# A change to a kernel

A Trainium2 kernel in raw Bass. Each change is traced through the code before it is run; then its result is given, and at the end why.

## The inputs

From the reference program:

~~~python
D_MODEL = 1024
BATCH = 1
SEQ = 256
DEPTH = 1
RET_HEADS = 4
RET_QK_DIM = 128
RET_V_DIM = 256
RET_CHUNK = 128
RET_QK_W = RET_HEADS * RET_QK_DIM
RET_V_W = RET_HEADS * RET_V_DIM
NA_HEADS = 8
NA_HEAD_DIM = 64
NA_W = NA_HEADS * NA_HEAD_DIM
GRID_W = 64
NA_WIN_ROWS = 8
NA_WIN_COLS = 16
NA_Q_BLOCK_COLS = 16
NA_K_BLOCK_COLS = 32
NA_REL_ROWS = 2 * NA_WIN_ROWS - 1
NA_REL_COLS = 2 * NA_WIN_COLS - 1
D_FF = 2816
RMS_EPS = 1e-6
ROPE_BASE = 10000.0
NEG_INF = -1e30
MIX_SPLITS = (RET_QK_W, RET_QK_W, RET_V_W, RET_V_W, NA_W, NA_W, NA_W, D_MODEL, D_MODEL)
MIX_IN_W = sum(MIX_SPLITS)
DEPTH_2 = 2
N_MIXERS = 2
N_A = (DEPTH_2 + 1) // 2
N_B = DEPTH_2 // 2
WIDTH = 3 * D_MODEL // 2
LRU_HEADS = 12
LRU_BLOCK = WIDTH // LRU_HEADS
CONV_A = 4
CONV_B = 3
LRU_C = 8.0
NORM_EPS = 1e-6
_drawn_inputs = setup_inputs
def setup_inputs(seed=0):
    out = dict(first_inputs(seed))
    for name, value in second_inputs(seed + 1).items():
        if name != "x":
            out[name + "_2"] = value
    return out
def setup_inputs(seed=0):
    import zlib
    import numpy as np
    out = dict(_drawn_inputs(seed))
    spreads = {}
    factors = {'na_rel_bias': 8.0,
     'ffn2_post_norm': 3.031,
     'norm_g_2': 3.491,
     'a_conv_b_2': 3.123,
     'a_gate_b_2': 8.0,
     'final_g_2': 2.836}
    for name, (base, spread) in spreads.items():
        noise = np.random.default_rng([zlib.crc32(name.encode()), seed]).standard_normal(out[name].shape)
        drawn = base * np.exp(spread * noise) if base else spread * noise
        out[name] = __import__('jax').numpy.asarray(drawn.astype(out[name].dtype))
    for name, factor in factors.items():
        out[name] = (out[name] * factor).astype(out[name].dtype)
    return out
~~~

## The kernel

This version passes the check below. Parts that the changes do not touch are left out, as marked.

~~~python
from contextlib import ExitStack
import numpy as np
import concourse.bass as bass
from concourse import mybir
F32 = mybir.dt.float32
F32R = mybir.dt.float32r
ALU = mybir.AluOpType
ACT = mybir.ActivationFunctionType
P = 128
S = 256
T = S // P
DM = 1024
KD = DM // P
FF = 2816
W2 = 1536
CH = W2 // P
RH, RQ, RV = 4, 128, 256
# ... lines 18 to 22 left out
BIG = 1e30
UNIT = 512
GROUP = 4 * UNIT
RING = 4
STAGES = [("f1_in", 22), ("f1_out", 11), ("mix_in", 26), ("na_out", 2), ("ret_out", 4), ("mix_out", 4),
          ("f2_in", 22), ("f2_out", 11), ("a_in", 12), ("a_out", 6), ("b_in", 24), ("b_out", 6)]
# ... lines 29 to 51 stand in the diff
                RELEASE.append(("acc", FIRST_ACC[_name] + (_g // 2 if _name.endswith("_in") else 0) + 1))
        else:
            RELEASE.append(("used", 1 + sum(kind == "used" for kind, _ in RELEASE)))
NORMS = [(0, False, 0.0, None), (1, True, 0.5, "f1_out"), (2, True, 1.0, "mix_out"), (3, True, 0.5, "f2_out"),
         (4, False, 1.0, "a_out"), (5, False, 1.0, "b_out")]
NEXT_GROUP = [FIRST_GROUP[name] for name in ("f1_in", "mix_in", "f2_in", "a_in", "b_in")] + [NG]
class Chain:
    def __init__(self, engine, semaphore):
        self.engine, self.semaphore, self.base, self.n = engine, semaphore, 0, 0
# ... lines 61 to 64 left out
def build(nc, weights, x_in, gains, ident_in, rot_in, colmask_in, dist_in, decay_in, lam_in, bias_in, gate_w_in,
          gate_b_in, conv_a_in, conv_ab_in, conv_b_in, out):
    with ExitStack() as ctx:
        base = nc.sbuf_base + (-nc.sbuf_base) % 32
        cursor = [base]
        def at(name, shape, dt, offset):
            return nc.alloc_sbuf_tensor_at(name, shape, dt, offset=offset)
# ... lines 72 to 77 left out
        def sem(name):
            return ctx.enter_context(nc.semaphore(name))
        raw = sb("raw", [P, RING, GROUP])
        w_hi = sb("w_hi", [P, RING, GROUP], F32R)
        w_lo = sb("w_lo", [P, RING, GROUP], F32R)
        xT_hi = sb("xT_hi", [P, KD, S], F32R)
        xT_lo = sb("xT_lo", [P, KD, S], F32R)
# ... lines 85 to 110 left out
        area = cursor[0]
        temp_at = nc.sbuf_usable_end - 4 * T * DM - 64
        temp_at = temp_at() if callable(temp_at) else temp_at
        temp_at -= temp_at % 32
        assert temp_at - area >= 67584, temp_at - area
        tmp = at("tmp", [P, T, DM], F32, temp_at)
        hT_hi = at("hT_hi", [P, FF // P, S], F32R, area)
# ... lines 118 to 123 stand in the diff
        yretT_hi = at("yretT_hi", [P, KD, S], F32R, area)
        yretT_lo = at("yretT_lo", [P, KD, S], F32R, area + 8192)
        rqT = at("rqT", [P, RH, S], F32, area + 16384)
        rkT = at("rkT", [P, RH, S], F32, area + 20480)
        m_ret = at("m_ret", [P, T, DM], F32, area + 16384)
        rv = at("rv", [P, T, RH * RV], F32, area + 24576)
        ynaT_hi = at("ynaT_hi", [P, NH // 2, S], F32R, area + 24576)
        ynaT_lo = at("ynaT_lo", [P, NH // 2, S], F32R, area + 28672)
# ... lines 132 to 156 left out
        acc = ctx.enter_context(nc.psum_tensor("acc", [P, T, 2, UNIT], F32))
        aux = ctx.enter_context(nc.psum_tensor("aux", [P, 4, UNIT], F32))
        landed = [sem(f"landed{i}") for i in range(RING)]
        half_landed, half_hi, half_lo = sem("half_landed"), sem("half_hi"), sem("half_lo")
        hi_done = sem("hi_done")
        lo_done = sem("lo_done")
        group_used = sem("group_used")
        acc_full = [sem(f"acc_full{t}") for t in range(T)]
# ... lines 165 to 170 stand in the diff
        consts_in = sem("consts_in")
        x_landed = [sem(f"x_landed{t}") for t in range(T)]
        ident_landed = sem("ident_landed")
        gain0_landed = sem("gain0_landed")
        gains_in = sem("gains_in")
# ... lines 176 to 203 left out
        ret_acc_full = sem("ret_acc_full")
# ... lines 205 to 217 left out
        def wait_acc_free(pe, t, n):
            a = ACC_ORDER[:n].count("A")
            v = n - a
            if a:
                pe.wait_ge(acc_free_act[t], a)
            if v:
# ... lines 224 to 229 stand in the diff
            sp.dma_start(x[:, 0, :], x_in[0:P, :]).then_inc(x_landed[0], 16)
            sp.dma_start(gain_pre[:], gains[0:1, :].partition_broadcast(P)).then_inc(gain0_landed, 16)
            for g in range(RING):
                if g == 0:
                    sp.dma_start(raw[:, 0, 0:GROUP // 2], weights[0][:, 0:GROUP // 2]).then_inc(half_landed, 16)
                    sp.dma_start(raw[:, 0, GROUP // 2:], weights[0][:, GROUP // 2:]).then_inc(landed[0], 16)
# ... lines 236 to 239 left out
            with sp.Fori(1, NG // RING) as lap:
                for s in range(RING):
                    sp.wait_ge(lo_done, lap * RING + (s + 1 - RING))
                    sp.dma_start(raw[:, s, :], weights[bass.ds(lap * RING + s, 1)].rearrange("a p n -> p (a n)"))\
                        .then_inc(landed[s], 16)
            for g in range(NG // RING * RING, NG):
                sp.wait_ge(lo_done, g + 1 - RING)
                sp.dma_start(raw[:, g % RING, :], weights[g]).then_inc(landed[g % RING], 16)
# ... lines 248 to 254 left out
        def _(pool):
# ... lines 256 to 264 left out
            for dst, src in ((colmask, colmask_in), (conv_a, conv_a_in), (conv_ab, conv_ab_in),
                             (conv_b, conv_b_in), (gate_b, gate_b_in), (rot, rot_in)):
                pool.dma_start(dst[:], src).then_inc(consts_in, 16)
# ... lines 268 to 283 left out
            pool.wait_ge(bank_full, FIRST_FILL["t1"] + 4)
# ... lines 285 to 301 left out
            for n in range(2 * T):
                t = n % T
                pool.wait_ge(acc_free_dve[t], ACC_ORDER[:FIRST_ACC["mix_in"] + 4 + n // T].count("V"))
# ... lines 305 to 319 left out
            def squares(m):
# ... lines 321 to 324 left out
                g.tensor_tensor(a_square[:], four, four, ALU.mult).then_inc(squares_ready, 1)
# ... lines 326 to 332 left out
            pool.wait_ge(lo_done, late)
            g.tensor_tensor(w_lo[:, late % RING], raw[:, late % RING], w_hi[:, late % RING].bitcast(F32), ALU.subtract)\
                .then_inc(lo_done, 1)
# ... lines 336 to 338 left out
        def _(act):
            a = nc.scalar
            step = Chain(act, act_step)
            split = [0]
            def round_group(g, slot=None, wait_used=True):
                slot = g % RING if slot is None else slot
                lap = g // RING if isinstance(g, int) else None
# ... lines 346 to 352 stand in the diff
                    round_group(split[0])
                    split[0] += 1
            def round_in_loop(base_group, i, i0, b, per=4):
                slot = (base_group + b) % RING
# ... lines 357 to 363 stand in the diff
                a.activation(dst, source if source is not None else aux[:, bank], ACT.Copy, scale=scale)\
                    .then_inc(bank_hi, 1)
            def norm(n, post, factor, stage_name):
                def root(t, which):
                    c = which * 2 + t
                    step(a.activation(tmp[:, t], acc[:, t] if which == 0 else x[:, t], ACT.Square,
                                      accum_out=sumsq[:, c:c + 1]))
                    a.activation(std[:, c:c + 1], sumsq[:, c:c + 1], ACT.Sqrt, bias=eps1[:], scale=1.0 / DM)\
                        .then_inc(post_std if which == 0 else pre_std, 1)
                def first(t):
                    if post:
                        act.wait_ge(acc_full[t], FIRST_ACC[stage_name] + 1)
                        root(t, 0)
                def second(t):
                    if post:
                        act.wait_ge(x_ready, 2 * (n - 1) + t + 1)
                    elif n:
                        act.wait_ge(acc_free_dve[t], ACC_ORDER[:FIRST_ACC[stage_name] + 1].count("V"))
# ... lines 382 to 391 left out
                if n == 0:
# ... lines 393 to 395 left out
                    a.activation(w_hi[:, 0, 0:GROUP // 2], raw[:, 0, 0:GROUP // 2], ACT.Copy).then_inc(half_hi, 1)
                    act.wait_ge(landed[0], 16)
                    a.activation(w_hi[:, 0, GROUP // 2:], raw[:, 0, GROUP // 2:], ACT.Copy).then_inc(hi_done, 1)
# ... lines 399 to 424 left out
            def swiglu(which, normed):
                st = f"{which}_in"
                g0, c0, f0 = FIRST_GROUP[st], FIRST_ACC[st], FIRST_FILL[st]
                prods0 = ACC_ORDER[:c0].count("V")
                def silu(j, par, t):
                    act.wait_ge(acc_full[t], c0 + 1 + j)
                    if not (isinstance(j, int) and j == 0 and prods0 == 0):
                        act.wait_ge(acc_free_dve[t], prods0 + j)
                    a.activation(silu_g[:, t], acc[:, t, par, 0:256], ACT.Silu).then_inc(gate_ready[t], 1)
                def hidden_hi(j, par):
# ... lines 435 to 446 stand in the diff
                    silu(0, 0, 1)
                    silu(1, 1, 0)
                else:
                    silu(0, 0, 0)
                    silu(1, 1, 0)
                    round_to(g0 + 5)
                    silu(0, 0, 1)
# ... lines 454 to 473 stand in the diff
                    act.wait_ge(pT_full, s - 1)
                a.activation(prob[:, s % 2], neg_s[:, s % 2], ACT.Exp, bias=neg_max[:, s:s + 1], scale=-1.0,
                             accum_out=prob_sum[:, s:s + 1]).then_inc(p_ready, 1)
            def ret_squares(h):
                act.wait_ge(bank_full, FIRST_FILL["rp"] + h + 1)
# ... lines 479 to 486 left out
            for c in range(13):
                for t in range(T):
# ... lines 489 to 492 left out
                    act.wait_ge(acc_full[t], c0 + c + 1)
                    if c < 2:
                        if c:
                            act.wait_ge(bank_full, FIRST_FILL["nq"] + t + 1)
# ... lines 497 to 502 left out
                    elif c in (7, 8):
                        i = a.activation(y_ret[:, t, (c - 7) * 512:(c - 6) * 512], source, ACT.Tanh, scale=0.5)
                        i.then_inc(gate_ready[t], 1)
                    elif c >= 9:
                        dst, col = (m_ret, c - 9) if c < 11 else (m_na, c - 11)
# ... lines 508 to 540 left out
            g0, c0, f0 = FIRST_GROUP["a_in"], FIRST_ACC["a_in"], FIRST_FILL["a_in"]
            def conv_start(f):
                act.wait_ge(bank_full, f0 + f + 1)
# ... lines 544 to 567 left out
            def stage_columns(c, t):
                act.wait_ge(acc_full[t], c0 + c + 1)
                if c:
                    act.wait_ge(bank_full, f0 + 2 * c)
                if c < 3:
                    act_frees(t, a.activation(a_stage[:, t], acc[:, t, c % 2], ACT.Copy))
                else:
                    a.activation(a_stage[:, t], acc[:, t, c % 2], ACT.Tanh, scale=0.5).then_inc(gate_ready[t], 1)
            def each(do, *numbers):
# ... lines 577 to 628 left out
            g0, c0, f0 = FIRST_GROUP["b_in"], FIRST_ACC["b_in"], FIRST_FILL["b_in"]
# ... lines 630 to 635 left out
            def b_hi(j, par):
                act.wait_ge(b_y_ready, 1 + j)
                dst = yT_hi[:, j, :] if isinstance(j, int) else yT_hi[:, bass.ds(j, 1), :].rearrange("p a q -> p (a q)")
# ... lines 639 to 662 left out
        def _(dve):
            v = nc.vector
            step = Chain(dve, dve_step)
            split = [0]
            def low_group(g, slot):
                dve.wait_ge(hi_done, g + 1)
                v.tensor_tensor(w_lo[:, slot], raw[:, slot], w_hi[:, slot].bitcast(F32), ALU.subtract)\
                    .then_inc(lo_done, 1)
            def low_to(n):
                while split[0] < min(n, NG):
                    low_group(split[0], split[0] % RING)
                    split[0] += 1
            def low_half(g, half):
# ... lines 676 to 683 left out
                if half:
                    i.then_inc(lo_done, 1)
# ... lines 686 to 688 left out
            def low_in_loop(base_group, i, i0, b, per=4):
                low_group(i * per + (base_group + b - i0 * per), (base_group + b) % RING)
            def take_lo(stage_name, q, dst, hi, source, scale=None):
# ... lines 692 to 696 left out
                i.then_inc(bank_free, 1)
            def norm(n, post, factor, stage_name):
                posts = {1: 0, 2: 1, 3: 2}
                after = NEXT_GROUP[n]
                for t in range(T):
                    if n:
                        if t == 0:
                            dve.wait_ge(gains_in, (32, 64, 96, 112, 128)[n - 1])
                        if post:
# ... lines 706 to 709 left out
                            i.then_inc(acc_free_dve[t], 1)
                            dve.wait_ge(acc_free_dve[t], ACC_ORDER[:FIRST_ACC[stage_name] + 1].count("V"))
                            v.scalar_tensor_tensor(x[:, t], tmp[:, t], factor, x[:, t], ALU.mult, ALU.add)\
                                .then_inc(x_ready, 1)
                        else:
                            dve.wait_ge(acc_full[t], FIRST_ACC[stage_name] + 1)
                            v.tensor_tensor(x[:, t], acc[:, t].rearrange("p h n -> p (h n)"), x[:, t], ALU.add)\
                                .then_inc(acc_free_dve[t], 1)
# ... lines 718 to 727 left out
                    for h in range(2):
                        part = slice(h * 512, (h + 1) * 512)
                        v.scalar_tensor_tensor(tmp[:, t, part], x[:, t, part], rstd[:, 2 + t:3 + t],
                                               gain_pre[:, part], ALU.mult, ALU.mult).then_inc(xn_ready, 1)
# ... lines 732 to 767 left out
            def swiglu(which):
                st = f"{which}_in"
                g0, f0, q0 = FIRST_GROUP[st], FIRST_FILL[st], FIRST_SPLIT[st]
                gate0 = {"f1": 0, "f2": GATES_F2}[which]
                def up(j, par, t):
                    dve.wait_ge(gate_ready[t], gate0 + 1 + j)
                    if not (isinstance(j, int) and j < 2):
                        dve.wait_ge(bank_full, f0 - 1 + j)
                    v.tensor_tensor(prod[:, par, t], acc[:, t, par, 256:512], silu_g[:, t], ALU.mult)\
                        .then_inc(acc_free_dve[t], 1)
                def hidden_lo(j, par):
                    chunks = slice(2 * j, 2 * j + 2) if isinstance(j, int) else bass.ds(2 * j, 2)
# ... lines 780 to 791 stand in the diff
                    up(0, 0, 1)
                    up(1, 1, 0)
                else:
                    up(0, 0, 0)
                    up(1, 1, 0)
                    low_to(g0 + 5)
                    up(0, 0, 1)
# ... lines 799 to 813 stand in the diff
            def copy_fill(name, n, copies):
                dve.wait_ge(bank_full, FIRST_FILL[name] + n + 1)
                for k, (dst, src) in enumerate(copies):
                    i = v.tensor_copy(dst, src)
                i.then_inc(bank_free, 1)
            def heads_of(bank):
                return aux[:, bank].rearrange("p (c q) -> p c q", c=4)
            def rotate(t, par, n):
                source = acc[:, t, par].rearrange("p (h s i) -> p h s i", h=RH, s=2)
                turned = rot_b[:, t].rearrange("p (h s i) -> p h s i", h=RH, s=2)
# ... lines 824 to 829 left out
                i.then_inc(acc_free_dve[t], 1)
            for c in range(13):
                for t in range(T):
# ... lines 833 to 849 left out
                    if slot == 5:
                        for tt in range(T):
                            copy_fill("nk", tt, [(nkT[:, :, tt * P:(tt + 1) * P], heads_of(tt))])
                    low_to(g0 + 2 * c + 4 + t)
                    if c in (3, 4):
                        dve.wait_ge(acc_full[t], c0 + c + 1)
                        if c == 3:
                            dve.wait_ge(bank_full, FIRST_FILL["nk"] + t + 1)
                        else:
# ... lines 859 to 865 stand in the diff
                        if c == 8 and t == 1:
                            for tt in range(T):
                                dve.wait_ge(acc_free_dve[tt], ACC_ORDER[:c0 + c + 1].count("V"))
                    if 8 <= slot < 12:
                        name, dst = ("rq", rqT) if slot < 10 else ("rk", rkT)
                        copy_fill(name, t, [(dst[:, :, t * P:(t + 1) * P], heads_of(0))])
                    if 12 <= slot < 16:
                        h = slot - 12
                        dve.wait_ge(bank_full, FIRST_FILL["rs"] + h + 1)
# ... lines 875 to 877 left out
                        v.scalar_tensor_tensor(flat, aux[:, 0], RQ ** -0.5, flat, ALU.mult, ALU.mult)\
                            .then_inc(bank_free, 1)
# ... lines 880 to 886 left out
                    if 0 <= s - 2 < 16:
# ... lines 888 to 892 left out
                        v.tensor_scalar(y_na[:, n // NH, h * ND:(h + 1) * ND], aux[:, 3, 0:ND],
                                        prob_rec[:, n:n + 1], None, ALU.mult).then_inc(o_taken, 1)
# ... lines 895 to 903 left out
                    if 18 <= slot < 22:
# ... lines 905 to 909 left out
                        i.then_inc(bank_free, 1)
                        if h == RH - 1:
                            dve.wait_ge(bank_free, FIRST_FILL["rp"] + RH)
# ... lines 913 to 924 left out
                    if slot in (24, 25):
                        tt = slot - 24
                        cols = slice(tt * P, (tt + 1) * P)
                        for h in range(2):
                            chunks = slice(4 * h, 4 * h + 4)
# ... lines 930 to 932 left out
            for t in range(T):
                dve.wait_ge(acc_full[t], FIRST_ACC["na_out"] + 1)
                dve.wait_ge(acc_free_act[t], ACC_ORDER[:FIRST_ACC["na_out"]].count("A"))
                v.scalar_tensor_tensor(m_na[:, t], m_na[:, t], 1.0, acc[:, t].rearrange("p h n -> p (h n)"),
                                       ALU.add, ALU.mult).then_inc(acc_free_dve[t], 1)
            for t in range(T):
                dve.wait_ge(acc_free_dve[t], ACC_ORDER[:FIRST_ACC["na_out"] + 1].count("V"))
                if t == 1:
                    low_to(FIRST_GROUP["mix_out"] + 2)
                dve.wait_ge(ret_acc_full, t + 1)
# ... lines 943 to 948 left out
                if t == 0:
                    low_to(FIRST_GROUP["mix_out"] + 1)
                else:
                    low_to(FIRST_GROUP["mix_out"] + 4)
                for h in range(2):
                    cols, chunks = slice(t * P, (t + 1) * P), slice(4 * h, 4 * h + 4)
                    take_lo("merged", 2 * t + h, xT_lo[:, chunks, cols], xT_hi[:, chunks, cols], heads_of(2 * t + h),
                            scale=0.5)
            norm(*NORMS[2])
# ... lines 958 to 964 stand in the diff
                    for k in range(2):
                        ch = 2 * f + k
                        i = v.scalar_tensor_tensor(u[:, ch, lag:], aux[:, f % 2, k * S:(k + 1) * S - lag],
                                                   conv_a[:, ch, 3 - lag:4 - lag], u[:, ch, lag:], ALU.mult, ALU.add)
                        if k == 1 and lag < 3:
                            step(i)
                i.then_inc(bank_free, 1)
            def rates(m):
                dve.wait_ge(squares_ready, m + 1)
                v.scalar_tensor_tensor(ri[:, 4 * m:4 * m + 4, 0], a_square[:], 1.0, ri[:, 4 * m:4 * m + 4, 0],
                                       ALU.add, ALU.mult).then_inc(v_ready, 1)
# ... lines 976 to 985 left out
            def gated(n):
                dve.wait_ge(bank_full, f0 + 6 + n + 1)
                if n >= 2:
                    dve.wait_ge(bank_free, f0 + 6 + n - 1)
# ... lines 990 to 997 left out
            def branch_gate(c, t):
                dve.wait_ge(gate_ready[t], gate0 + c - 2)
                v.scalar_tensor_tensor(a_stage[:, t], a_stage[:, t], 1.0, acc[:, t, c % 2], ALU.add, ALU.mult)\
                    .then_inc(acc_free_dve[t], 1)
# ... lines 1002 to 1036 left out
            gated(5)
            gated_lo(4)
            split[0] += 1
            dve.wait_ge(lo_done, split[0])
            gated_lo(5)
            low_to(FIRST_GROUP["a_out"] + 6)
# ... lines 1043 to 1049 stand in the diff
                    dve.wait_ge(bank_full, f0 - 1 + j)
                v.tensor_tensor(b_prod[:, par, t], acc[:, t, par, 0:2 * P], b_gate[:, t], ALU.mult)\
                    .then_inc(acc_free_dve[t], 1)
            def tap(j, k):
                if isinstance(j, int):
                    return conv_b[:, j, k:k + 1]
                return conv_b[:, bass.ds(j, 1), k:k + 1].rearrange("p a b -> p (a b)")
            def b_short_conv(j, par):
                dve.wait_ge(bank_full, f0 + 1 + j)
# ... lines 1059 to 1064 left out
                v.tensor_tensor(b_y[:, par], aux[:, par, 0:S], b_conv[:], ALU.mult).then_inc(b_y_ready, 1)
            def b_lo(j, par):
                dve.wait_ge(bank_hi, q0 + 1 + j)
                one = (slice(j, j + 1) if isinstance(j, int) else bass.ds(j, 1))
                v.tensor_tensor(yT_lo[:, one, :].rearrange("p a q -> p (a q)"), b_y[:, par],
                                yT_hi[:, one, :].rearrange("p a q -> p (a q)").bitcast(F32), ALU.subtract)\
                    .then_inc(bank_free, 1)
# ... lines 1072 to 1102 left out
        def _(pe):
# ... lines 1104 to 1110 left out
            def column_tile(g, slot0, par, t, before_half=None):
                for half in range(2):
                    if before_half:
                        before_half(half)
                    by_halves = isinstance(g, int) and g == 0 and t == 0 and half == 0
                    if by_halves:
                        pe.wait_ge(half_lo, 1)
                    elif t == 0:
                        pe.wait_ge(lo_done, g + (half + 1))
                    for unit in range(4):
                        if by_halves and unit == 2:
                            pe.wait_ge(lo_done, 1)
                        i = product(acc[:, t, par], xT_hi, xT_lo, 4 * half + unit, t, (slot0 + half) % RING, unit,
                                    half == 0 and unit == 0, half == 1 and unit == 3)
                    if t == 1 and half == 0:
                        i.then_inc(group_used, 1)
                i.then_inc(acc_full[t], 1)
            def wait_operand(fills):
                pe.wait_ge(bank_free, fills)
            def out_tile(st, n, t, hi, lo, chunks, target, done, between=None):
                g = FIRST_GROUP[st] + n
                if t == 0:
                    pe.wait_ge(lo_done, g + 1)
# ... lines 1134 to 1141 left out
                elif t == 1:
                    i.then_inc(group_used, 1)
            def acc_target(t, half):
                return acc[:, t, half]
            def norm_transposes(n):
                def run(t):
                    for h in range(2):
                        pe.wait_ge(xn_ready, 4 * n + 2 * t + h + 1)
                        if FIRST_FILL[f"t{n}"]:
                            pe.wait_ge(bank_free, FIRST_FILL[f"t{n}"])
                        for c in range(4):
                            i = m.transpose(aux[:, 2 * t + h, c * P:(c + 1) * P],
                                            tmp[:, t, (4 * h + c) * P:(4 * h + c + 1) * P], ident[:])
# ... lines 1155 to 1167 stand in the diff
                            end = norm if t == 1 and n == groups - 1 else None
                            out_tile(st, n, t, hi, lo, chunks, acc_target, lambda t: (acc_full[t], 1),
                                     (lambda: norm_transposes(norm)(0)) if end else None)
                    if block[0] == 0:
                        after_first()
            def first_columns(n, st):
                run = norm_transposes(n)
                g0 = FIRST_GROUP[st]
                def operand(t):
                    return lambda half: wait_operand(FIRST_FILL[f"t{n}"] + 2 * t + half + 1)
                if n == 0:
                    run(0)
                wait_acc_free(pe, 0, FIRST_ACC[st])
# ... lines 1181 to 1191 left out
                wait_acc_free(pe, 1, FIRST_ACC[st])
                column_tile(g0, g0 % RING, 0, 1, operand(1))
                column_tile(g0 + 2, (g0 + 2) % RING, 1, 1)
            def swiglu(which, n):
                st = f"{which}_in"
                g0, c0, f0 = FIRST_GROUP[st], FIRST_ACC[st], FIRST_FILL[st]
                prods0 = ACC_ORDER[:c0].count("V")
                n_act = ACC_ORDER[:c0].count("A")
                n_dve = c0 - n_act
                def hidden_transposes(j, par):
                    for t in range(T):
                        pe.wait_ge(acc_free_dve[t], prods0 + 1 + j)
                    pe.wait_ge(bank_free, f0 if isinstance(j, int) and j < 2 else f0 - 1 + j)
                    for c in range(2):
                        for t in range(T):
# ... lines 1207 to 1228 stand in the diff
            def transposes(bank, source, n_free):
                pe.wait_ge(bank_free, n_free)
                for c in range(4):
                    i = m.transpose(aux[:, bank, c * P:(c + 1) * P], source[:, c * P:(c + 1) * P], ident[:])
                i.then_inc(bank_full, 1)
            def scores(s):
# ... lines 1235 to 1237 left out
                else:
                    pe.wait_ge(bank_free, FIRST_FILL["nk"] + 2)
# ... lines 1240 to 1257 left out
            def extras(slot):
# ... lines 1259 to 1271 left out
                if 12 <= slot < 16:
                    h = slot - 12
                    pe.wait_ge(bank_free, FIRST_FILL["rs"] + h)
# ... lines 1275 to 1278 left out
                if 18 <= slot < 22:
                    h = slot - 18
                    pe.wait_ge(bank_free, FIRST_FILL["rp"] + h)
# ... lines 1282 to 1313 left out
            for t in range(T):
                wait_acc_free(pe, t, FIRST_ACC["na_out"])
                if t == 0:
                    pe.wait_ge(bank_free, FIRST_FILL["yna"] + 2)
                for n in range(2):
                    out_tile("na_out", n, t, ynaT_hi, ynaT_lo, NH // 2, acc_target, lambda t: (acc_full[t], 1))
# ... lines 1320 to 1329 left out
            pe.wait_ge(bank_free, FIRST_FILL["yret"] + 4)
# ... lines 1331 to 1335 left out
            for t in range(T):
                wait_acc_free(pe, t, FIRST_ACC["mix_out"])
                for n in range(4):
                    pe.wait_ge(bank_free, FIRST_FILL["merged"] + 2 * t + n // 2 + 1)
                    out_tile("mix_out", n, t, xT_hi, xT_lo, KD, acc_target, lambda t: (acc_full[t], 1),
                             (lambda: norm_transposes(2)(0)) if t == 1 and n == 3 else None)
# ... lines 1342 to 1344 left out
            g0, c0, f0 = FIRST_GROUP["a_in"], FIRST_ACC["a_in"], FIRST_FILL["a_in"]
            def pair_transposes(c, banks):
                for k in range(2):
                    f = 2 * c + k
                    pe.wait_ge(bank_free, f0 + max(0, f - 1) if f < 8 else f0 + 6 if f < 10 else f0 + f - 3)
# ... lines 1350 to 1355 left out
            def lru_gates(ch):
                pe.wait_ge(bank_free, f0 + ch // 2 + 1)
# ... lines 1358 to 1384 left out
            out_stage("a_out", yT_hi, yT_lo, CH, lambda n: pe.wait_ge(bank_free, f0 + 6 + n + 1),
                      lambda: staged_transposes(5), 4)
            g0, c0, f0 = FIRST_GROUP["b_in"], FIRST_ACC["b_in"], FIRST_FILL["b_in"]
            n_dve = ACC_ORDER[:c0].count("V")
            def b_transposes(j, par):
                for t in range(T):
                    pe.wait_ge(acc_free_dve[t], n_dve + 1 + j)
                if isinstance(j, int) and j < 2:
                    pe.wait_ge(bank_free, f0)
# ... lines 1394 to 1400 left out
            def b_column(j, par):
                for t in range(T):
                    pe.wait_ge(acc_free_dve[t], n_dve - 1 + j)
# ... lines 1404 to 1408 left out
            with pe.Fori(1, 6) as i:
                for b in range(2):
                    b_column(i * 2 + b, b)
            out_stage("b_out", yT_hi, yT_lo, CH, lambda n: pe.wait_ge(bank_free, f0 + 2 * n + 2),
                      lambda: b_transposes(11, 1))
def _stream(inputs):
    def columns(w, order):
# ... lines 1416 to 1427 stand in the diff
                    for n, c in (("nq", 0), ("nk", 0), ("nv", 0), ("rq", 0), ("rk", 0), ("rv", 0), ("rv", 1),
                                 ("rg", 0), ("rg", 1), ("gr", 0), ("gr", 1), ("gn", 0), ("gn", 1))])
    a_cols = np.array([np.arange(W2 + 512 * c, W2 + 512 * (c + 1)) for c in range(3)]
                      + [np.arange(512 * c, 512 * (c + 1)) for c in range(3)])
# ... lines 1432 to 1440 stand in the diff
    padded = np.pad(rows, ((0, 0), (0, 0), (GW - 1 - REL_C // 2, GW - 1 - REL_C // 2)))
    return np.stack([padded[:, :, GW - 1 - c:2 * GW - 1 - c] for c in range(GW)])
def _by_chunk(v):
    v = np.asarray(v)
    return np.moveaxis(v.reshape(v.shape[:-1] + (CH, P)), (-1, -2), (0, 1))
# ... lines 1446 to 1487 left out
~~~

## The check

Each version is built for the chip and then run in the instruction-level simulator with its race detector on. The run must end, and the outputs must be finite and agree with the reference within bounds. A version can fail by a data race, a semaphore race, a deadlock, NaN or inf, wrong values, a read of memory that it has not written, or a refusal by the build. The simulator fills memory that was never written with NaN and refuses most reads of bytes that still belong to an earlier tile.

## Change 1, to the kernel above

~~~diff
--- before.py
+++ after.py
@@ -29,23 +29,28 @@
 NG = sum(n for _, n in STAGES)
 FIRST_GROUP = {name: sum(n for _, n in STAGES[:i]) for i, (name, _) in enumerate(STAGES)}
 GROUPS = dict(STAGES)
-ACC_READERS = {"f1_in": "V" * 11, "f1_out": "V", "mix_in": "AAAVVAAVVAAAA", "na_out": "V", "mix_out": "V",
-               "f2_in": "V" * 11, "f2_out": "V", "a_in": "AAAVVV", "a_out": "V", "b_in": "V" * 12, "b_out": "V"}
+ACC_READERS = {"f1_in": "V" * 2, "f1_out": "V", "mix_in": "AAAVVAAVVAAAA", "na_out": "V", "mix_out": "V",
+               "f2_in": "V" * 2, "f2_out": "V", "a_in": "AAAVVV", "a_out": "V", "b_in": "V" * 12, "b_out": "V"}
 ACC_ORDER = "".join(ACC_READERS.values())
 FIRST_ACC = {}
 for _name in ACC_READERS:
     FIRST_ACC[_name] = sum(len(v) for k, v in ACC_READERS.items() if k in FIRST_ACC)
-FILL_COUNTS = [("t0", 4), ("f1_in", 11), ("t1", 4), ("nq", 2), ("nk", 2), ("rq", 2), ("rk", 2), ("rs", 4), ("rp", 4),
-               ("yna", 2), ("yret", 4), ("merged", 4), ("t2", 4), ("f2_in", 11), ("t3", 4),
+FILL_COUNTS = [("t0", 4), ("f1_in", 2), ("t1", 4), ("nq", 2), ("nk", 2), ("rq", 2), ("rk", 2), ("rs", 4), ("rp", 4),
+               ("yna", 2), ("yret", 4), ("merged", 4), ("t2", 4), ("f2_in", 2), ("t3", 4),
                ("a_in", 12), ("t4", 4), ("b_in", 12)]
 FIRST_FILL = {name: sum(n for _, n in FILL_COUNTS[:i]) for i, (name, _) in enumerate(FILL_COUNTS)}
-SPLIT_COUNTS = [("t0", 4), ("f1_in", 11), ("t1", 4), ("yna", 2), ("yret", 4), ("merged", 4), ("t2", 4),
-                ("f2_in", 11), ("t3", 4), ("gate", 6), ("t4", 4), ("b_in", 12)]
+SPLIT_COUNTS = [("t0", 4), ("f1_in", 2), ("t1", 4), ("yna", 2), ("yret", 4), ("merged", 4), ("t2", 4),
+                ("f2_in", 2), ("t3", 4), ("gate", 6), ("t4", 4), ("b_in", 12)]
 FIRST_SPLIT = {name: sum(n for _, n in SPLIT_COUNTS[:i]) for i, (name, _) in enumerate(SPLIT_COUNTS)}
+STRAIGHT = 4
+TURNED = 18
+TURNED_BEFORE = {"f1_in": 0, "f2_in": TURNED}
 RELEASE = []
 for _name, _n in STAGES:
     for _g in range(_n):
-        if _name.endswith("_in") and _g % 2 or _name.endswith("_out") and _g == _n - 1:
+        if _name in TURNED_BEFORE and _g >= STRAIGHT:
+            RELEASE.append(("turned", TURNED_BEFORE[_name] + _g - STRAIGHT + 1))
+        elif _name.endswith("_in") and _g % 2 or _name.endswith("_out") and _g == _n - 1:
             if _name == "ret_out":
                 RELEASE.append(("ret", T))
             else:
@@ -118,6 +123,8 @@
         hT_lo = at("hT_lo", [P, FF // P, S], F32R, area + 22528)
         silu_g = at("silu_g", [P, T, 256], F32, area + 45056)
         prod = at("prod", [P, 2, T, 256], F32, area + 47104)
+        silu_c = at("silu_c", [P, 2, S], F32, area + 51200)
+        prod_c = at("prod_c", [P, 2, S], F32, area + 53248)
         nqT = [at(f"nqT{i}", [P, NH // 2, S], F32, area + 4096 * i) for i in range(2)]
         nkT = at("nkT", [P, NH // 2, S], F32, area + 8192)
         nv = at("nv", [P, T, NH * ND], F32, area + 12288)
@@ -165,6 +172,11 @@
         acc_free_act = [sem(f"acc_free_act{t}") for t in range(T)]
         acc_free_dve = [sem(f"acc_free_dve{t}") for t in range(T)]
         gate_ready = [sem(f"gate_ready{t}") for t in range(T)]
+        turned_full = sem("turned_full")
+        silu_ready = sem("silu_ready")
+        prod_ready = sem("prod_ready")
+        chunk_hi = sem("chunk_hi")
+        chunk_lo = sem("chunk_lo")
         bank_full = sem("bank_full")
         bank_hi = sem("bank_hi")
         bank_free = sem("bank_free")
@@ -224,6 +236,8 @@
                 pe.wait_ge(acc_free_dve[t], v)
         def act_frees(t, instruction):
             instruction.then_inc(acc_free_act[t], 1)
+        def turned_bank(b):
+            return acc[:, 1 - b % 4 // 2, b % 2]
         block = ctx.enter_context(nc.Block())
         @block.sync
         def _(sp):
@@ -346,7 +360,8 @@
                 act.wait_ge(landed[slot], 16 * (lap + 1))
                 if g >= RING:
                     kind, n = RELEASE[g - RING]
-                    act.wait_ge({"used": group_used, "acc": acc_full[1], "ret": ret_acc_full}[kind], n)
+                    act.wait_ge({"used": group_used, "acc": acc_full[1], "ret": ret_acc_full,
+                                 "turned": turned_full}[kind], n)
                 a.activation(w_hi[:, slot], raw[:, slot], ACT.Copy).then_inc(hi_done, 1)
             def round_to(n):
                 while split[0] < min(n, NG):
@@ -357,7 +372,9 @@
                 lap0 = (base_group + b) // RING
                 act.wait_ge(landed[slot], (i * (16 * per // RING)) + (16 * (lap0 + 1) - i0 * (16 * per // RING)))
                 kind, n = RELEASE[base_group + b - RING]
-                act.wait_ge({"used": group_used, "acc": acc_full[1]}[kind], i * (per // 2) + (n - i0 * (per // 2)))
+                each = per if kind == "turned" else per // 2
+                act.wait_ge({"used": group_used, "acc": acc_full[1], "turned": turned_full}[kind],
+                            i * each + (n - i0 * each))
                 a.activation(w_hi[:, slot], raw[:, slot], ACT.Copy).then_inc(hi_done, 1)
             def take_hi(stage_name, n, dst, bank, source=None, scale=1.0):
                 act.wait_ge(bank_full, FIRST_FILL[stage_name] + n + 1)
@@ -435,12 +452,17 @@
                     act.wait_ge(bank_full, f0 + 1 + j)
                     dst = hT_hi[:, bass.ds(2 * j, 2), :] if not isinstance(j, int) else hT_hi[:, 2 * j:2 * j + 2, :]
                     a.activation(dst, aux[:, par].rearrange("p (c q) -> p c q", c=2), ACT.Copy).then_inc(bank_hi, 1)
-                def column(j, par, rounds):
-                    rounds()
-                    silu(j, par, 0)
-                    if not (isinstance(j, int) and j == 0):
-                        hidden_hi(j - 1, 1 - par)
-                    silu(j, par, 1)
+                c_before = TURNED_BEFORE[st]
+                def chunk_silu(n, b):
+                    act.wait_ge(turned_full, n + (c_before + 1))
+                    if not (isinstance(n, int) and n < 2):
+                        act.wait_ge(prod_ready, n + (c_before - 1))
+                    a.activation(silu_c[:, b % 2], turned_bank(b)[:, 0:S], ACT.Silu).then_inc(silu_ready, 1)
+                def chunk_round(n, b):
+                    act.wait_ge(prod_ready, n + (c_before + 1))
+                    dst = hT_hi[:, STRAIGHT + n, :] if isinstance(n, int) else \
+                        hT_hi[:, bass.ds(n + STRAIGHT, 1), :].rearrange("p a q -> p (a q)")
+                    a.activation(dst, prod_c[:, b % 2], ACT.Copy).then_inc(chunk_hi, 1)
                 if g0 == 0:
                     silu(0, 0, 0)
                     round_to(g0 + 5)
@@ -454,20 +476,31 @@
                 round_to(g0 + 6)
                 silu(1, 1, 1)
                 hidden_hi(0, 0)
-                with act.Fori(1, 5) as i:
-                    for b in range(2):
-                        column(i * 2 + b, b, lambda: [round_in_loop(g0 + 6, i, 1, 2 * b + h) for h in range(2)])
-                split[0] += 16
-                column(10, 0, lambda: round_to(g0 + 24))
+                for n in range(4):
+                    round_to(g0 + 7 + n)
+                    chunk_silu(n, n)
+                    if n == 0:
+                        hidden_hi(1, 1)
+                    else:
+                        chunk_round(n - 1, n - 1)
+                with act.Fori(1, 4) as i:
+                    for b in range(4):
+                        round_in_loop(g0 + 10, i, 1, b)
+                        chunk_silu(i * 4 + b, b)
+                        chunk_round(i * 4 + (b - 1), b + 3)
+                split[0] += 12
+                for n in range(16, TURNED):
+                    round_to(g0 + 7 + n)
+                    chunk_silu(n, n)
+                    chunk_round(n - 1, n - 1)
+                chunk_round(TURNED - 1, TURNED - 1)
                 round_to(g0 + 25)
-                hidden_hi(10, 0)
                 g1, n1 = FIRST_GROUP[f"{which}_out"], GROUPS[f"{which}_out"]
                 round_to(g1 + n1)
                 load_sqrt()
             swiglu("f1", 0)
             norm(*NORMS[1])
             g0, c0 = FIRST_GROUP["mix_in"], FIRST_ACC["mix_in"]
-            gates = [11, 11]
             def exp_step(s):
                 act.wait_ge(s_reduced, s + 1)
                 if s >= 2:
@@ -780,12 +813,18 @@
                     dve.wait_ge(bank_hi, q0 + 1 + j)
                     v.tensor_tensor(hT_lo[:, chunks, :], aux[:, par].rearrange("p (c q) -> p c q", c=2),
                                     hT_hi[:, chunks, :].bitcast(F32), ALU.subtract).then_inc(bank_free, 1)
-                def column(j, par, lows):
-                    lows()
-                    up(j, par, 0)
-                    if not (isinstance(j, int) and j == 0):
-                        hidden_lo(j - 1, 1 - par)
-                    up(j, par, 1)
+                c_before = TURNED_BEFORE[st]
+                def chunk_up(n, b):
+                    dve.wait_ge(silu_ready, n + (c_before + 1))
+                    if not (isinstance(n, int) and n < 2):
+                        dve.wait_ge(chunk_lo, n + (c_before - 1))
+                    v.tensor_tensor(prod_c[:, b % 2], turned_bank(b)[:, S:2 * S], silu_c[:, b % 2], ALU.mult)\
+                        .then_inc(prod_ready, 1)
+                def chunk_low(n, b):
+                    dve.wait_ge(chunk_hi, n + (c_before + 1))
+                    dst, hi = (hT_lo[:, STRAIGHT + n, :], hT_hi[:, STRAIGHT + n, :]) if isinstance(n, int) else \
+                        [x[:, bass.ds(n + STRAIGHT, 1), :].rearrange("p a q -> p (a q)") for x in (hT_lo, hT_hi)]
+                    v.tensor_tensor(dst, prod_c[:, b % 2], hi.bitcast(F32), ALU.subtract).then_inc(chunk_lo, 1)
                 if g0 == 0:
                     up(0, 0, 0)
                     low_to(g0 + 5)
@@ -799,15 +838,27 @@
                 low_to(g0 + 6)
                 up(1, 1, 1)
                 hidden_lo(0, 0)
-                with dve.Fori(1, 5) as i:
-                    for b in range(2):
-                        column(i * 2 + b, b, lambda: [low_in_loop(g0 + 6, i, 1, 2 * b + h) for h in range(2)])
-                split[0] += 16
-                column(10, 0, lambda: low_to(g0 + 24))
+                for n in range(4):
+                    low_to(g0 + 7 + n)
+                    chunk_up(n, n)
+                    if n == 0:
+                        hidden_lo(1, 1)
+                    else:
+                        chunk_low(n - 1, n - 1)
+                with dve.Fori(1, 4) as i:
+                    for b in range(4):
+                        low_in_loop(g0 + 10, i, 1, b)
+                        chunk_up(i * 4 + b, b)
+                        chunk_low(i * 4 + (b - 1), b + 3)
+                split[0] += 12
+                for n in range(16, TURNED):
+                    low_to(g0 + 7 + n)
+                    chunk_up(n, n)
+                    chunk_low(n - 1, n - 1)
+                chunk_low(TURNED - 1, TURNED - 1)
                 low_to(g0 + 25)
-                hidden_lo(10, 0)
                 low_to(FIRST_GROUP[f"{which}_out"] + GROUPS[f"{which}_out"])
-            GATES_F2 = 11 + 2
+            GATES_F2 = 2 + 2
             swiglu("f1")
             norm(*NORMS[1])
             g0, c0 = FIRST_GROUP["mix_in"], FIRST_ACC["mix_in"]
@@ -859,7 +910,7 @@
                             dve.wait_ge(bank_full, FIRST_FILL["rq"] + t + 1)
                         rotate(t, par, T * (c - 3) + t)
                     if c in (7, 8):
-                        dve.wait_ge(gate_ready[t], 11 + c - 6)
+                        dve.wait_ge(gate_ready[t], 2 + c - 6)
                         part = y_ret[:, t, (c - 7) * 512:(c - 6) * 512]
                         v.scalar_tensor_tensor(part, part, 1.0, acc[:, t, par], ALU.add, ALU.mult)\
                             .then_inc(acc_free_dve[t], 1)
@@ -958,7 +1009,7 @@
             swiglu("f2")
             norm(*NORMS[3])
             g0, c0, f0 = FIRST_GROUP["a_in"], FIRST_ACC["a_in"], FIRST_FILL["a_in"]
-            gate0 = GATES_F2 + 11
+            gate0 = GATES_F2 + 2
             def conv_rest(f):
                 dve.wait_ge(conv_head, 2 * f + 2)
                 for lag in (1, 2, 3):
@@ -1043,7 +1094,7 @@
             low_to(FIRST_GROUP["b_in"] + 1)
             norm(*NORMS[4])
             g0, c0, f0, q0 = FIRST_GROUP["b_in"], FIRST_ACC["b_in"], FIRST_FILL["b_in"], FIRST_SPLIT["b_in"]
-            gate0 = GATES_F2 + 11 + 3
+            gate0 = GATES_F2 + 2 + 3
             def b_products(j, par, t):
                 dve.wait_ge(gate_ready[t], j * 2 + (gate0 + 2))
                 if not (isinstance(j, int) and j < 2):
@@ -1155,13 +1206,14 @@
                         i.then_inc(bank_full, 1)
                 return run
             def out_stage(st, hi, lo, chunks, wait_chunk=lambda n: None, after_first=lambda: None, norm=None,
-                          last=3):
+                          last=3, free_banks=lambda t: None):
                 groups = chunks // 2
                 blocks = [(0, 1)] + [(n,) for n in range(2, groups - last)] + [tuple(range(groups - last, groups))]
                 for block in blocks:
                     for t in range(T):
                         if block[0] == 0:
                             wait_acc_free(pe, t, FIRST_ACC[st])
+                            free_banks(t)
                         for n in block:
                             if t == 0:
                                 wait_chunk(n)
@@ -1207,22 +1259,41 @@
                             i = m.transpose(aux[:, par, c * S + t * P:c * S + (t + 1) * P],
                                             prod[:, par, t, c * P:(c + 1) * P], ident[:])
                     i.then_inc(bank_full, 1)
-                def column(j, par):
-                    for t in range(T):
-                        pe.wait_ge(acc_free_dve[t], n_dve - 1 + j)
-                        column_tile(g0 + 2 * j, (g0 + 2 * par) % RING, par, t)
-                        if t == 0:
-                            hidden_transposes(j - 1, 1 - par)
+                c_before = TURNED_BEFORE[st]
+                def turned_chunk(c, b):
+                    pe.wait_ge(lo_done, c + (g0 + STRAIGHT + 1))
+                    if isinstance(c, int) and c < 4:
+                        pe.wait_ge(acc_free_dve[1 - c // 2], n_dve + 1 + c % 2)
+                    else:
+                        pe.wait_ge(prod_ready, c + (c_before - 3))
+                    slot = (g0 + STRAIGHT + b) % RING
+                    for half in range(2):
+                        dst = turned_bank(b)[:, half * S:(half + 1) * S]
+                        for k in range(KD):
+                            w = slice(2 * P * k + P * half, 2 * P * k + P * (half + 1))
+                            m.matmul(dst, w_hi[:, slot, w], xT_hi[:, k, :], start=k == 0, stop=False)
+                            m.matmul(dst, w_hi[:, slot, w], xT_lo[:, k, :], start=False, stop=False)
+                            i = m.matmul(dst, w_lo[:, slot, w], xT_hi[:, k, :], start=False, stop=k == KD - 1)
+                    i.then_inc(turned_full, 1)
                 first_columns(n, st)
                 hidden_transposes(0, 0)
-                with pe.Fori(1, 5) as i:
-                    for b in range(2):
-                        column(i * 2 + b, b)
-                column(10, 0)
+                for c in range(4):
+                    turned_chunk(c, c)
+                    if c == 0:
+                        hidden_transposes(1, 1)
+                with pe.Fori(1, 4) as i:
+                    for b in range(4):
+                        turned_chunk(i * 4 + b, b)
+                for c in range(16, TURNED):
+                    turned_chunk(c, c)
                 def wait_chunk(g):
-                    pe.wait_ge(bank_free, f0 + g + 1)
-                out_stage(f"{which}_out", hT_hi, hT_lo, FF // P, wait_chunk, lambda: hidden_transposes(10, 0),
-                          n + 1, 4)
+                    if g < STRAIGHT // 2:
+                        pe.wait_ge(bank_free, f0 + g + 1)
+                    else:
+                        pe.wait_ge(chunk_lo, c_before + 2 * g - STRAIGHT + 2)
+                def free_banks(t):
+                    pe.wait_ge(prod_ready, c_before + (TURNED if t else TURNED - 2))
+                out_stage(f"{which}_out", hT_hi, hT_lo, FF // P, wait_chunk, lambda: None, n + 1, 4, free_banks)
             pe.wait_ge(ident_landed, 16)
             swiglu("f1", 0)
             g0, c0 = FIRST_GROUP["mix_in"], FIRST_ACC["mix_in"]
@@ -1416,12 +1487,16 @@
         w = w.reshape(KD, P, -1)[:, :, order]
         w = w.reshape(2, 4, P, order.shape[0], UNIT).transpose(3, 0, 2, 1, 4)
         return w.reshape(-1, P, GROUP)
+    def chunks(w, order):
+        w = w.reshape(KD, P, -1)[:, :, order]
+        return w.transpose(2, 1, 0, 3).reshape(-1, P, GROUP)
     def rows(w):
         return w.reshape(-1, 2, P, DM).transpose(0, 2, 1, 3).reshape(-1, P, GROUP)
     def blocks(parts, width, at):
         each = at[1] // width
         return np.array([[p * at[1] + b * width + i for p in parts for i in range(width)] for b in range(each)])
-    ff = blocks((0, 1), 256, (0, FF))
+    ff = blocks((0, 1), 256, (0, FF))[:STRAIGHT // 2]
+    ff_chunks = blocks((0, 1), P, (0, FF))[STRAIGHT:]
     mix_starts = {"rq": 0, "rk": 512, "rv": 1024, "rg": 2048, "nq": 3072, "nk": 3584, "nv": 4096,
                   "gr": 4608, "gn": 5632}
     mix = np.array([np.arange(mix_starts[n] + 512 * c, mix_starts[n] + 512 * (c + 1))
@@ -1432,9 +1507,9 @@
     b_cols = blocks((0, 1, 3, 2), P, (0, W2))
     a = {k: np.asarray(v) for k, v in inputs.items()}
     return np.concatenate([
-        columns(a["ffn1_w_in"][0], ff), rows(a["ffn1_w_out"][0]), columns(a["w_mix_in"][0], mix),
+        columns(a["ffn1_w_in"][0], ff), chunks(a["ffn1_w_in"][0], ff_chunks), rows(a["ffn1_w_out"][0]), columns(a["w_mix_in"][0], mix),
         rows(a["w_na_out"][0]), rows(a["w_ret_out"][0]), rows(a["w_mix_out"][0]),
-        columns(a["ffn2_w_in"][0], ff), rows(a["ffn2_w_out"][0]), columns(a["a_w_in_2"][0], a_cols),
+        columns(a["ffn2_w_in"][0], ff), chunks(a["ffn2_w_in"][0], ff_chunks), rows(a["ffn2_w_out"][0]), columns(a["a_w_in_2"][0], a_cols),
         rows(a["a_w_out_2"][0]), columns(a["b_w_in_2"][0], b_cols), rows(a["b_w_out_2"][0])])
 def _bias_windows(rel):
     rows = rel[:, REL_R // 2 - (GR - 1):REL_R // 2 + GR]
~~~

### Trace

1. Hunks in order.
- Tables: `f1_in`/`f2_in` drop from 11 to 2 in `ACC_READERS`, `FILL_COUNTS`, `SPLIT_COUNTS`. New `STRAIGHT = 4`, `TURNED = 18`; `RELEASE` gets kind "turned".
- `silu_c`, `prod_c` [P,2,256] at area+51200, +53248.
- Five new semaphores.
- `turned_bank(b)`: one bank of `acc`.
- `round_group`, `round_in_loop` accept "turned".
- ACT `chunk_silu`, `chunk_round`; new loops; `gates` and `hidden_hi(10, 0)` removed.
- DVE `chunk_up`, `chunk_low`; new loops; `GATES_F2 = 4`; gate offsets 11→2.
- PE `out_stage` gains `free_banks`; `turned_chunk`; new `wait_chunk`.
- Host: `chunks`, `ff_chunks`.

2. Space. `prod` [P,2,2,256] is 4096 bytes: 47104..51200. `silu_c` 51200..53248, `prod_c` 53248..55296, under 67584. Mixer tensors aliasing these bytes are left out; they belong to other stages.

3. Host layout. `blocks((0,1), 128, ...)` gives 22 rows of 128 gate + 128 up columns; `[4:]` leaves 18. `ff[:2]` gives 4 groups covering hidden chunks 0..3; 4+18 = 22 groups. `chunks` yields per partition [KD,256] = 2048 = `GROUP`. The slice `256k + 128half` matches. Output is [128 hidden, 256 tokens], gate in half 0, the layout of `hT[:, 4+n, :]`.

4. `turned_bank`: b=0 → acc[1,0]; 1 → acc[1,1]; 2 → acc[0,0]; 3 → acc[0,1]. `chunk_round(i*4-1, 3)` uses parity 1 for an odd chunk; b=1 passes 4, parity 0 for chunk 4i. Tail chunks 16, 17 give b%4 = 0, 1, slot (g0+4+16)%4 = group slot. Both halves start a group in one bank; the Trainium skill, "PSUM — Partial Sum Buffer", states the start flag clears bits, not data, and half 0 is complete by then. ACT reads after `turned_full`, DVE after `silu_ready`, so no engines share the bank at once.

5. First bank reuse. c=0 waits `acc_free_dve[1] >= n_dve+1` (`up(0,0,1)`, reader of acc[1,0]); c=1 `n_dve+2` (`up(1,1,1)`); c=2, 3 likewise for t=0. Each `up` follows its `silu` through `gate_ready`. c=4 waits `prod_ready >= 1`, chunk 0's `chunk_up`; c=17 waits 14, chunk 13, same bank.

6. `silu_c`: n≥2 waits `prod_ready >= n-1`, i.e. chunk n-2's `chunk_up`. `prod_c`: `chunk_up(n)` waits `chunk_lo >= n-1`, chunk n-2's low, which itself waited `chunk_hi`. For f2, n<2: the earlier users are a whole mixer earlier. `chunk_low` reads `prod_c` on the engine that wrote it, ordered through `prod_ready` → `chunk_round` → `chunk_hi`.

7. Rounding progress, f1 (g0=0). `round_to(n)` rounds groups below n. Before the loop: `round_to(6)` rounds through group 5. n=0..3: `round_to(7..10)` rounds groups 6, 7, 8, 9; `split = 10`. The loop rounds base 10, i=1..3, b=0..3: groups 10..21; split = 22. Tail: `round_to(23)` group 22, `round_to(24)` group 23, then `round_to(25)`, then on to 33. So before `chunk_silu(n)` group n+6 is rounded, which needs release of group n+2 = chunk n-2, `turned_full >= n-1`. PE chunk n needs `lo_done >= n+5` (group n+4), supplied two steps earlier. No cycle.

8. `round_in_loop` release count. b=0: `RELEASE[6]` = ("turned", 3); b=3: `RELEASE[9]` = ("turned", 6). With each=4: i=1 waits 3; i=2, group 14 releases group 10 = chunk 6, value 7 = 8+3-4. i=3, b=3: group 21, group 17 = chunk 13, 14 = 12+6-4. All four base entries are "turned". `landed`: group 10, lap0=2, i=1 gives 48; i=2 gives 64 for group 14 (lap 3). Correct. `w_lo` of the slot is rewritten after `hi_done`, hence after the release.

9. "used" counts. Groups 0, 2 remain "used", incremented by `column_tile` at t=1; groups 1, 3 are "acc" `FIRST_ACC+1`, `+2`. Turned groups add no "used" entry and PE adds no `group_used` for them, so later counts stay aligned.

10. Early steps n=0, 1. `round_to(7)` rounds group 6, releasing group 2 ("used" 2), done in `first_columns`. Group 7 needs `acc_full[1] >= 2`, also `first_columns`. `chunk_silu(0)` waits PE chunk 0, which needs `lo_done >= 5` and `up(0,0,1)`, both before in DVE order. PE first runs `hidden_transposes(0,0)`, needing `up(0,·)` only. Then `hidden_transposes(1,1)` needs `up(1,1,t)` and `bank_free >= f0`; ACT `hidden_hi(1,1)` follows `chunk_silu(0)`; DVE `hidden_lo(1,1)` follows `chunk_up(0)`. PE chunk 1 needs group 5, done. The chain advances.

11. Tail into `f1_out` (g1=22). Groups 22..25 release chunks 14..17 (`turned_full` 15..18). `round_to(24)` before `chunk_silu(17)` needs chunk 15. Group 26 releases 22, "used" by `out_stage`. Does PE reach it? Block (0,1), t=0: `free_banks(0)` waits `prod_ready >= 16`, chunks 14, 15 in acc[0,*]; t=1 waits 18, chunks 16, 17 in acc[1,*]. DVE emits all `chunk_up` before `low_to(25)`. Tiles 0, 1 need `lo_done` 23, 24, given by `low_to(23)`, `low_to(24)`. The last block with `last=4` holds groups 29..32, four slots, which fits `RING`.

12. `wait_chunk`. g=0, 1 wait `bank_free >= f0+1, f0+2` (the two `hidden_lo`). g=2 uses hT chunks 4, 5 = turned 0, 1: waits `chunk_lo >= 2`. g=10: chunks 20, 21 = turned 16, 17: waits 18. The removed `hidden_transposes(10,0)` carried waits only for its own work. `norm_transposes(1)` waits `bank_free >= FIRST_FILL["t1"]` = 6 = 4+2.

13. `xT` and `hT` lifetimes. Turned matmuls read all 256 tokens of `xT`; `first_columns` waited `operand(1)` for t=1 (printed) and t=0 (left out) earlier on PE. The next norm rewrites `xT` after `acc_full`, and matmuls complete in program order per the Trainium skill, "TensorE: Matmul & The Clock Gate". For f2, `hT` chunks overwrite mixer bytes after norm 2; `silu_c` is written after `turned_full`, which follows PE's norm-2 work and the mixer's end.

14. Gate counts. f1 gives 2 per t, mix gives 2 (c=7, 8: waits 3, 4), f2 base 4, `a_in` base 6 with waits 7..9, `b_in` base 9. These match the `gate_ready` increments. `gates` is removed; uses at left-out lines 489 to 492 cannot be seen.

15. f2. g0 = 22+11+26+2+4+4 = 69; slots use `(g0+4+b)%4` on PE and `(base+b)%4` on ACT, both equal group%4. `landed`: group 79, lap0=19 → 320; i=2 group 83, lap 20 → 336. Group 80: lap0=20 → 336. Release entries carry `c_before = 18`. PE c=4 waits `prod_ready >= 19`.

16. Operand legality. `m.matmul` uses float32r stationary [128,128] and moving [128,256], output 256 fp32 within one bank. `chunk_up` has one PSUM input. Immediate offsets such as `i*4 + (b-1) + c_before + 1` stay non-negative at runtime; `bass.ds(n+4, 1)` spans 7..18, within 22. The unpack of a two-element list is valid; the comprehension variable `x` is local. All loop waits in PE use runtime `c`, taking the `prod_ready` branch.

17. Semaphore increments. Each new semaphore has one incrementing engine. `lo_done` and `hi_done` keep their single order.

18. Weighing. No printed line yields a cycle, an unordered access or a miscount. The riskiest new access is the first `f_out` write into acc[1,*] while chunks 16, 17 are read; `pe.wait_ge(prod_ready, c_before + (TURNED if t else TURNED - 2))` closes it. Residual risk lies in aliasing of `silu_c`/`prod_c` with left-out mixer tensors. The forecast is a pass.

Verdict before the run: it passes the check (chance of passing: 80 in 100).

### Result

The version passed the check. It also gave the right result on a Trainium2 chip.

## Why change 1 passed

A near version failed with a data race:

~~~text
PsumBankConflict: PSUM bank conflict (core 0): Activation READ(acc) and the earlier PE WRITE(acc) both use PSUM bank 2, partitions 0-31, and nothing orders them: the earlier instruction is PE instruction #159 and engine Activation is only synchronized with PE instructions through #140.
Prior Instruction I-3079 :  PE Matmult out=[dt.float32@acc_set+1280:[[2048, 128], [1, 256]]] in=[dt.float32r@xT_hi_52_set+1536:[[2048, 128], [1, 256]], dt.float32r@w_hi_50_set+1664:[[8192, 128], [1, 128]]] start_tensor_calc=False stop_tensor_calc=False tile_size=(128, 128) tile_position=(0, 0) 
[cut]
~~~

From that version to this one:

~~~diff
--- before.py
+++ after.py
@@ -50,5 +50,5 @@
     for _g in range(_n):
         if _name in TURNED_BEFORE and _g >= STRAIGHT:
-            RELEASE.append(("turned", 2 * (TURNED_BEFORE[_name] + _g - STRAIGHT + 1)))
+            RELEASE.append(("turned", TURNED_BEFORE[_name] + _g - STRAIGHT + 1))
         elif _name.endswith("_in") and _g % 2 or _name.endswith("_out") and _g == _n - 1:
             if _name == "ret_out":
@@ -373,5 +373,5 @@
                 act.wait_ge(landed[slot], (i * (16 * per // RING)) + (16 * (lap0 + 1) - i0 * (16 * per // RING)))
                 kind, n = RELEASE[base_group + b - RING]
-                each = 2 * per if kind == "turned" else per // 2
+                each = per if kind == "turned" else per // 2
                 act.wait_ge({"used": group_used, "acc": acc_full[1], "turned": turned_full}[kind],
                             i * each + (n - i0 * each))
@@ -455,5 +455,5 @@
                 c_before = TURNED_BEFORE[st]
                 def chunk_silu(n, b):
-                    act.wait_ge(turned_full, n * 2 + (2 * c_before + 1))
+                    act.wait_ge(turned_full, n + (c_before + 1))
                     if not (isinstance(n, int) and n < 2):
                         act.wait_ge(prod_ready, n + (c_before - 1))
@@ -817,5 +817,4 @@
                 def chunk_up(n, b):
                     dve.wait_ge(silu_ready, n + (c_before + 1))
-                    dve.wait_ge(turned_full, n * 2 + (2 * c_before + 2))
                     if not (isinstance(n, int) and n < 2):
                         dve.wait_ge(chunk_lo, n + (c_before - 1))
@@ -1276,5 +1275,5 @@
                             m.matmul(dst, w_hi[:, slot, w], xT_lo[:, k, :], start=False, stop=False)
                             i = m.matmul(dst, w_lo[:, slot, w], xT_hi[:, k, :], start=False, stop=k == KD - 1)
-                        i.then_inc(turned_full, 1)
+                    i.then_inc(turned_full, 1)
                 first_columns(n, st)
                 hidden_transposes(0, 0)
~~~

The tightest place is the bank that `turned_chunk` fills: gate in columns 0:256, up in 256:512, one PSUM bank. The Trainium skill, "PSUM — Partial Sum Buffer", gives the rule: two engines on one bank and quadrant collide even on disjoint columns.

Here `i.then_inc(turned_full, 1)` stands after the `half` loop, so it fires on the last of 48 matmuls, and `chunk_silu` waits `n + (c_before + 1)`. ScalarE reads only once both halves are written. VectorE follows through `silu_ready`, and the bank's next writer, chunk n+4, waits `prod_ready`.

The near version incremented inside the `half` loop and waited `n * 2 + (2 * c_before + 1)`, which the gate half alone meets. The message matches: `acc_set+1280` is 1024 + 256, the up half of `acc[:, 1, 0]`, bank 2. `xT_hi` +1536 gives k = 6, and `w_hi` +1664 is 256·6 + 128. That matmul is number 3·6 + 1 = 19 of the up half, and #159 − #140 = 19. The reader is the Silu in `chunk_silu`, the only ScalarE read of `acc[:, 1, 0]` released by the gate half's last matmul (#140), and slot 0 of `w_hi` places the chunk in `f1_in`; the printed part names only "Activation READ(acc)". The near version on a chip: not run.

The trace in hindsight. One detail is false: step 10 says `hidden_transposes(0,0)` needs `up(0,·)` only, but it also waits `bank_free >= f0`, a count that `operand(1)` in `first_columns` has already waited for, so the conclusion stands. Step 4 decided it: "ACT reads after `turned_full`, DVE after `silu_ready`", though it did not quote the increment's place outside the `half` loop. Step 18 ranked the `free_banks` wait as the riskiest; the near run shows the fault arose at the Silu read against the up-half matmuls. Steps 2, 6 (f2, n<2), 13 and 14 rested on left-out lines. The pass settles those doubts for the check: aliasing of `silu_c`/`prod_c` with mixer tensors, the t=0 operand wait, and the removal of `gates`.

To carry over. When two matmul groups are packed into one PSUM bank and quadrant, and TensorE does not wait for the reader of the first before it starts the second, check that the semaphore a ScalarE or VectorE reader waits on fires after the last matmul into that bank, not after the last one into the columns it reads.
